# A change to a kernel

A Trainium2 kernel in raw Bass. Each change is traced through the code before it is run; then its result is given, and at the end why.

## The inputs

From the reference program:

~~~python
D_MODEL = 1024
BATCH = 1
SEQ = 256
DEPTH = 2
N_EVEN = (DEPTH + 1) // 2
N_ODD = DEPTH // 2
D_PLE = 256
D_FF = 2816
EPS = 1e-6
N_NORMS = 5
NEG_BIG = -1e30
F_MIN = 1e-6
LB_MAX = 0.999
A_HEADS = 8
A_HEAD_DIM = 64
A_WIDTH = A_HEADS * A_HEAD_DIM
A_CHUNK = 128
B_HEADS = 4
B_KEY_DIM = 128
B_VAL_DIM = 128
B_KW = B_HEADS * B_KEY_DIM
B_VW = B_HEADS * B_VAL_DIM
B_CHUNK = 64
EVEN_IN = 2 * A_WIDTH + 2 * B_KW + 2 * B_VW
EVEN_OUT = A_WIDTH + B_VW
C_HEADS = 8
C_NOPE = 128
C_ROPE = 64
C_V = 128
C_QK = C_NOPE + C_ROPE
Q_LORA = 384
KV_LORA = 256
ODD_IN = Q_LORA + KV_LORA + C_ROPE
ATTN_BLOCK = 128
ROPE_THETA = 10000.0
ATTN_SCALE = C_QK ** -0.5
DEPTH_2 = 1
ATTN_HEADS = 6
ATTN_HEAD_DIM = 64
ATTN_WIDTH = ATTN_HEADS * ATTN_HEAD_DIM
MOBA_BLOCK = 256
MOBA_TOPK = 3
MOBA_QUERY_CHUNK = 64
SSD_HEADS = 6
SSD_HEAD_DIM = 64
SSD_WIDTH = SSD_HEADS * SSD_HEAD_DIM
SSD_GROUPS = 2
SSD_STATE = 128
SSD_CONV = 4
SSD_CHUNK = 128
XBC_WIDTH = SSD_WIDTH + 2 * SSD_GROUPS * SSD_STATE
def setup_inputs(seed=0):
    out = dict(first_inputs(seed))
    for name, value in second_inputs(seed + 1).items():
        if name != "x":
            out[name + "_2"] = value
    return out
def setup_inputs(seed=0):
    import zlib
    import numpy as np
    out = dict(_drawn_inputs(seed))
    spreads = {}
    factors = {'gmlp_v_norm': 8.0,
     'gmlp_b_s': 8.0,
     'hgrn_out_norm': 8.0,
     'mla_q_a_norm': 8.0,
     'mla_kv_a_norm': 8.0,
     'mla_q_norm': 8.0,
     'mla_k_norm': 8.0,
     'conv_b_2': 7.12,
     'd_skip_2': 23.657,
     'ssd_norm_2': 15.111,
     'norm_ffn_2': 2.918,
     'norm_mix_2': 3.086,
     'dt_bias_2': 2.812,
     'a_log_2': 3.428,
     'pool_scale_2': 8.0}
    for name, (base, spread) in spreads.items():
        noise = np.random.default_rng([zlib.crc32(name.encode()), seed]).standard_normal(out[name].shape)
        drawn = base * np.exp(spread * noise) if base else spread * noise
        out[name] = __import__('jax').numpy.asarray(drawn.astype(out[name].dtype))
    for name, factor in factors.items():
        out[name] = (out[name] * factor).astype(out[name].dtype)
    return out
~~~

## The kernel

This version passes the check below. Parts that the changes do not touch are left out, as marked.

~~~python
import math
from contextlib import ExitStack
import concourse.bass as bass
from concourse import mybir
class Steps:
    def __init__(self, sem, names, calls=1):
        self.sem, self.names, self.calls, self.said = sem, names, calls, 0
    def after(self, name, call=0):
        return call * len(self.names) + self.names.index(name) + 1
    def done(self, instruction, name, call=0):
        self.said += 1
        assert self.said == self.after(name, call), (name, self.names[(self.said - 1) % len(self.names)])
        instruction.then_inc(self.sem, 1)
def build_block(nc, io, out):
    f32, f32r, i32 = mybir.dt.float32, mybir.dt.float32r, mybir.dt.int32
    ALU, ACT, AX = mybir.AluOpType, mybir.ActivationFunctionType, mybir.AxisListType
    P = 128
    T, D = io["x"].shape[1:]
    TT = T // P
    KT = D // P
    FF = io["ffn_w_gate"].shape[3]
    HC = 256
    NCH = FF // HC
# ... lines 24 to 30 stand in the diff
    base, total = [], 0
    for name in PLAN:
        base.append(total)
        total += SLOTS_OF[name]
    FEATURES_OF = {"ffn": [KT], "even": [KT, KT], "ple": [2, KT], "mla": [KT, 5, KT], "hybrid": [KT, KT]}
    features_base, banks_so_far, calls_so_far = [], 0, 0
    call_base, bank_base = [], []
# ... lines 38 to 44 left out
            calls_so_far += c > 0 and name == "even"
    GAINS, MIX2, FFN2, QA, KVA, BS, LB, QN, KN = 0, 80, 88, 96, 99, 101, 109, 113, 114
    ROWS_A = 115
    CONVW, CONVB, ROWS_B = 0, 28, 35
    with ExitStack() as stack:
        def sb(name, shape, dt=f32):
# ... lines 51 to 59 stand in the diff
        htl = sb("htl", [P, KT, T], f32r)
        silu_g = sb("silu_g", [P, TT, HC])
        prod = sb("prod", [P, TT, HC])
        prod_h = sb("prod_h", [P, 2, T], f32r)
        prod_l = sb("prod_l", [P, 2, T], f32r)
        r_diag = silu_g[:, 0, :].rearrange("p (t n) -> p t n", t=TT)
        ident = sb("ident", [P, P])
        rows_a = sb("rows_a", [P, P])
        rows_b = sb("rows_b", [P, P])
        cols = sb("cols", [P, ROWS_A])
        conv_cols = sb("conv_cols", [P, ROWS_B])
        r_row = sb("r_row", [P, T])
        ones = sb("ones", [P, P])
        mean_sq = sb("mean_sq", [P, TT])
        rstd = sb("rstd", [P, TT])
        minus_half = sb("minus_half", [P, 16])
        gain_row = sb("gain_row", [P, D])
        vnorm = sb("vnorm", [P, 512])
        onorm = sb("onorm", [P, 128])
        qk_norm = sb("qk_norm", [P, 2, 64])
        ssd_gain = sb("ssd_gain", [P, 384])
        pool_gain = sb("pool_gain", [P, 256])
        dt_bias = sb("dt_bias", [P, 6])
        a_log = sb("a_log", [P, 6])
        d_skip = sb("d_skip", [P, 6])
        inv_freq = sb("inv_freq", [P, 32])
        pos_i = sb("pos_i", [P, TT], i32)
        lb = sb("lb", [P, 3, 4])
        arena = sb("arena", [P, 20552])
# ... lines 89 to 91 left out
        raw_loaded = [sem(f"raw_loaded{r}") for r in range(RING)]
        high_ready = sem("high_ready")
        split_ready = sem("split_ready")
        weights_used = sem("weights_used")
# ... lines 96 to 111 left out
        silu_ready = sem("silu_ready")
        prod_ready = sem("prod_ready")
        prod_turned = sem("prod_turned")
        prod_high = sem("prod_high")
        prod_low = sem("prod_low")
# ... lines 117 to 121 left out
            def __init__(self, s):
                self.sem, self.n = s, 0
            def __call__(self, eng, instruction):
                self.n += 1
                instruction.then_inc(self.sem, 1)
                eng.wait_ge(self.sem, self.n)
# ... lines 128 to 134 stand in the diff
        def raw_view(n, k, w):
            return raw[:, n % RING, 0:k * w].rearrange("p (k n) -> p k n", k=k)
        width = [SLOT] * total
        for s, name in enumerate(PLAN):
            if name == "mla":
                width[base[s] + 2] = 8 * 192
# ... lines 141 to 146 left out
        def split_high(act, n):
            act.wait_ge(raw_loaded[n % RING], 32 * (n // RING + 1))
            if n >= RING:
                act.wait_ge(weights_used, n - RING + 1)
            nc.scalar.activation(wh[:, n % RING, 0:width[n]], raw[:, n % RING, 0:width[n]], ACT.Copy)\
              .then_inc(high_ready, 1)
        def split_low(dve, n):
            dve.wait_ge(high_ready, n + 1)
            nc.vector.tensor_tensor(wl[:, n % RING, 0:width[n]], raw[:, n % RING, 0:width[n]],
                                    wh[:, n % RING, 0:width[n]].bitcast(f32), ALU.subtract)\
              .then_inc(split_ready, 1)
        class Ahead:
            def __init__(self, split):
                self.split, self.n = split, 0
            def through(self, eng, n):
                while self.n <= min(n, total - 1):
                    self.split(eng, self.n)
                    self.n += 1
            def before(self, eng, n):
                self.through(eng, n + RING - 1)
        act_ahead, dve_ahead = Ahead(split_high), Ahead(split_low)
        def take_slot(pe, n):
            pe.wait_ge(split_ready, n + 1)
        def product(o, xh, xl, a, b, first, last):
            nc.tensor.matmul(o, xh, b, start=first, stop=False)
            nc.tensor.matmul(o, xh, a, start=False, stop=False)
            return nc.tensor.matmul(o, xl, a, start=False, stop=last)
        def by_rows(outs, k, n, kk, w, first, last, off=0, cols_n=None):
            c = cols_n or w
            a, b = wh[:, n % RING, kk * w + off:kk * w + off + c], wl[:, n % RING, kk * w + off:kk * w + off + c]
            for tt in range(TT):
                m = product(outs[tt], hth[:, k, tt * P:(tt + 1) * P], htl[:, k, tt * P:(tt + 1) * P], a, b, first, last)
            return m
        def by_columns(o, k, n, kk, w, off, first, last):
            c = kk * w + off
            a, b = wh[:, n % RING, c:c + P], wl[:, n % RING, c:c + P]
            nc.tensor.matmul(o, b, hth[:, k, :], start=first, stop=False)
            nc.tensor.matmul(o, a, hth[:, k, :], start=False, stop=False)
            return nc.tensor.matmul(o, a, htl[:, k, :], start=False, stop=last)
        def project_out(pe, s, c, n, by_halves=True, rest=None, order=(0, 1, 2, 3)):
            for j in range(4):
                take_slot(pe, n + j)
                turned_by(pe, s, c, j + 1)
                pieces = [(kk, half, tt) for kk in range(2) for half in range(2) for tt in range(TT)]
                if j == 3:
                    pieces.sort(key=lambda v: v[1] if by_halves else v[2])
                for i, (kk, half, tt) in enumerate(pieces):
                    k, at = 2 * order[j] + kk, kk * D + half * 512
                    m = product(bank(4 + 2 * tt + half), hth[:, k, tt * P:(tt + 1) * P], htl[:, k, tt * P:(tt + 1) * P],
                                wh[:, (n + j) % RING, at:at + 512], wl[:, (n + j) % RING, at:at + 512], j + kk == 0, j + kk == 4)
# ... lines 197 to 200 left out
                m.then_inc(weights_used, 1)
        def load_square(sp, n, w, order=(0, 1, 2, 3)):
            v = w.rearrange("(k p) n -> p k n", p=P)
            for s, b in enumerate(order):
                load_slot(sp, n + s, [(raw_view(n + s, 2, D)[:, j:j + 1, :], v[:, 2 * b + j:2 * b + j + 1, :])
                                      for j in range(2)])
        def load_columns(sp, n, w, c0, c):
            v = w.rearrange("(k p) n -> p k n", p=P)
            for s in range(2):
                load_slot(sp, n + s, [(raw_view(n + s, 4, c)[:, 2 * j:2 * j + 2, :],
                                       v[:, 4 * s + 2 * j:4 * s + 2 * j + 2, c0:c0 + c]) for j in range(2)])
        def rows_product(pe, n, outs, first_of=None, halfway=None):
            for half in range(2):
                take_slot(pe, n + half)
                for kk in range(4):
                    if first_of is not None and kk % 2 == 0:
                        turned_by(pe, first_of, 0, 2 * half + kk // 2 + 1)
                    m = by_rows(outs, 4 * half + kk, n + half, kk, 512, half + kk == 0, half + kk == 4)
                m.then_inc(weights_used, 1)
                if half == 0 and halfway is not None:
                    halfway()
        def columns_product(pe, n, outs, w, first_of=None):
            for half in range(2):
                take_slot(pe, n + half)
                for kk in range(4):
                    if first_of is not None and kk % 2 == 0:
                        turned_by(pe, first_of, 0, 2 * half + kk // 2 + 1)
                    for j, o in enumerate(outs):
                        m = by_columns(o, 4 * half + kk, n + half, kk, w, j * P, half + kk == 0, half + kk == 4)
                m.then_inc(weights_used, 1)
        def turn_bank(b, n_k, src, to):
            for k in range(2 * b, min(2 * b + 2, n_k)):
                for tt in range(TT):
                    at = (k % 2) * T + tt * P
                    m = nc.tensor.transpose(ps[:, to, at:at + P], src[:, tt, k * P:(k + 1) * P], ident[:, :])
            m.then_inc(turned, 1)
        def turn_x(pe, s, b, to):
# ... lines 238 to 241 left out
            turn_bank(b, KT, x, to)
        def turn_act(act, s, c, n_k, gain=None, banks=(0, 1, 2, 3), dst=None, part=None, order=(0, 1, 2, 3)):
            dst = hth if dst is None else dst
            for i in range(*(part or (0, (n_k + 1) // 2))):
                b = order[i]
                act.wait_ge(turned, bank_base[s][c] + i + 1)
                for k in range(2 * b, min(2 * b + 2, n_k)):
                    o = (k % 2) * T
                    g = 1.0 if gain is None else cols[:, gain + k:gain + k + 1]
                    m = nc.scalar.activation(dst[:, k, :], ps[:, banks[b], o:o + T], ACT.Copy, scale=g)
                m.then_inc(cols_high, 1)
        def turn_dve(dve, s, c, n_k, gain=None, banks=(0, 1, 2, 3), dst=None, dst_h=None, part=None, order=(0, 1, 2, 3)):
            dst = htl if dst is None else dst
            dst_h = hth if dst_h is None else dst_h
            for i in range(*(part or (0, (n_k + 1) // 2))):
                b = order[i]
                dve.wait_ge(cols_high, bank_base[s][c] + i + 1)
                for k in range(2 * b, min(2 * b + 2, n_k)):
                    o = (k % 2) * T
                    g = 1.0 if gain is None else cols[:, gain + k:gain + k + 1]
                    m = nc.vector.scalar_tensor_tensor(out=dst[:, k, :], in0=ps[:, banks[b], o:o + T], scalar=g,
                                                       in1=dst_h[:, k, :].bitcast(f32), op0=ALU.mult, op1=ALU.subtract)
# ... lines 264 to 266 left out
        def norm_act(act, s, gain, banks=(0, 1, 2, 3)):
            if gain is not None:
                turn_act(act, s, 0, KT, gain, banks, part=(0, 2))
                act_ahead.through(act, base[s] + 1)
# ... lines 271 to 284 left out
        def norm_dve(dve, s, gain, banks=(0, 1, 2, 3)):
            turn_dve(dve, s, 0, KT, gain, banks, part=(0, 2))
            dve_ahead.through(dve, base[s] + 1)
# ... lines 288 to 304 left out
        def add_result(dve, s, scale):
            dve_ahead.before(dve, base[s] + SLOTS_OF[PLAN[s]] - 1)
            for half in range(2):
                if half == 0:
                    dve.wait_ge(half_ready, len([p for p in PLAN[:s] if p != "ple"]) + 1)
                else:
                    dve.wait_ge(weights_used, base[s] + SLOTS_OF[PLAN[s]])
# ... lines 312 to 315 left out
        def ffn_load(sp, n, w_gate, w_up, w_down):
# ... lines 317 to 319 left out
            def gate_up(slot, half, c0):
                v = raw_view(slot, 4, 2 * HC)
                return [(v[:, :, 0:HC], g[:, 4 * half:4 * half + 4, bass.ds(c0, HC)]),
                        (v[:, :, HC:2 * HC], u[:, 4 * half:4 * half + 4, bass.ds(c0, HC)])]
            def down(slot, k0):
                v = raw_view(slot, 2, D)
# ... lines 326 to 337 stand in the diff
                m = by_rows([bank(b), bank(b + 1)], k, place, k % 4, 2 * HC, k == 0, k == KT - 1)
                if k % 4 == 3:
                    m.then_inc(weights_used, 1)
            def down(place, first, last, halfway=None):
                h, l = (last_h, last_l) if last else (prod_h, prod_l)
                pieces = [(kk, tt, half) for kk in range(2) for tt in range(TT) for half in range(2)]
                if last:
                    pieces.sort(key=lambda v: v[2])
                for i, (kk, tt, half) in enumerate(pieces):
                    at = kk * D + half * 512
                    m = product(bank(4 + 2 * tt + half), h[:, kk, tt * P:(tt + 1) * P], l[:, kk, tt * P:(tt + 1) * P],
                                wh[:, place % RING, at:at + 512], wl[:, place % RING, at:at + 512],
                                first and kk == 0, last and kk == 1)
                    if last and i == 3:
                        m.then_inc(half_ready, 1)
                    if halfway is not None and i == 3:
                        halfway()
                m.then_inc(weights_used, 1)
            def turn_product(b=2):
                for kk in range(2):
                    for tt in range(TT):
# ... lines 359 to 373 stand in the diff
            if s == 0:
                turn_x(pe, s, 2, FFN_BANKS[2])
                turn_x(pe, s, 3, FFN_BANKS[3])
            take_slot(pe, n)
            for b in range(4):
                turned_by(pe, s, 0, b + 1)
                if b == 2:
                    take_slot(pe, n + 1)
                for k in (2 * b, 2 * b + 1):
                    gate_up(n + b // 2, k)
# ... lines 384 to 386 left out
            for half in range(2):
                take_slot(pe, n + 2 + half)
                for kk in range(4):
                    gate_up(n + 2 + half, 4 * half + kk, 2)
                if half == 0:
                    pe.wait_ge(prod_ready, f * NCH + 1)
                    turn_product(0)
            pe.wait_ge(prod_low, f * NCH + 1)
            take_slot(pe, n + 4)
# ... lines 396 to 403 stand in the diff
            c = NCH - 1
            for half in range(2):
                take_slot(pe, n + 3 * c - 1 + half)
                for kk in range(4):
                    gate_up(n + 3 * c - 1 + half, 4 * half + kk)
            pe.wait_ge(prod_low, c + f * NCH)
            take_slot(pe, n + 3 * c + 1)
            down(n + 3 * c + 1, False, False, turn_last)
            pe.wait_ge(prod_low, (f + 1) * NCH)
# ... lines 413 to 488 stand in the diff
        last_h, last_l = hth[:, KT - 2:KT, :], htl[:, KT - 2:KT, :]
        FFN_GAIN = [GAINS, GAINS + 2 * KT, GAINS + 5 * KT, GAINS + 7 * KT, FFN2]
        fs = {s: PLAN[:s].count("ffn") for s in range(len(PLAN))}
        ple_gate = Steps(sem("ple_act"), ["sigmoid0", "sigmoid1", "squares0", "squares1"], 2)
        ple_vector = Steps(sem("ple_dve"), ["product0", "product1"], 2)
        ple_rstd = Steps(sem("ple_pool"), ["rstd0", "rstd1"], 2)
        p_loaded = sem("p_loaded")
        tile_ready = sem("tile_ready")
        p_rows = arena[:, 0:TT * HC].rearrange("p (t n) -> p t n", t=TT)
# ... lines 498 to 502 left out
        def ple_load(sp, s, l):
            n = base[s]
            v = io["ple_w_proj"][l].rearrange("(k p) n -> p k n", p=P)
            load_slot(sp, n, [(raw_view(n, 2, D)[:, j:j + 1, :], v[:, j:j + 1, :]) for j in range(2)])
            load_square(sp, n + 1, io["ple_w_gate"][l])
        PLE_BANKS = (4, 6, 5, 7)
        def ple_pe(pe, s, l):
# ... lines 510 to 516 left out
            for kk in range(2):
                for tt in range(TT):
                    for half in range(2):
                        c = kk * D + half * 512
                        m = product(bank(2 * tt + half), prod_h[:, kk, tt * P:(tt + 1) * P], prod_l[:, kk, tt * P:(tt + 1) * P],
                                    wh[:, n % RING, c:c + 512], wl[:, n % RING, c:c + 512], kk == 0, kk == 1)
            m.then_inc(weights_used, 1)
            turned_by(pe, s, 1, 4)
            project_out(pe, s, 1, n + 1, by_halves=False)
        def ple_act(act, s, l):
# ... lines 527 to 530 left out
            turn_act(act, s, 0, 2, dst=prod_h)
# ... lines 532 to 534 left out
            act_ahead.before(act, n + 4)
            for tt in range(TT):
                if tt == 0:
                    act.wait_ge(tile_ready, l + 1)
                else:
                    act.wait_ge(weights_used, n + 5)
# ... lines 541 to 553 left out
        def ple_dve(dve, s, l):
            n = base[s]
            turn_dve(dve, s, 0, 2, dst=prod_l, dst_h=prod_h)
            turn_dve(dve, s, 1, KT, GAINS + (5 * l + 3) * KT, PLE_BANKS)
            dve_ahead.before(dve, n + 4)
# ... lines 559 to 583 left out
        def scaled_rows(dst, b, func, w=512):
            for tt in range(TT):
                m = nc.scalar.activation(dst[:, tt, :], bank(b + tt, w), func, scale=rstd[:, tt:tt + 1])
# ... lines 587 to 625 left out
        EV_ACT = Steps(sem("even_act"), ["sigmoid", "log", "exp_km", "exp_mid", "exp_b", "exp_ke", "exp_gap", "exp_last", "v", "w_cols",
                                         "av", "u", "keys", "g", "o_copied", "o_squared"])
        EV_DVE = Steps(sem("even_dve"), ["f", "floor", "cum", "diff_mid", "diff_end", "diff_gap", "diff_last", "queries", "keys0",
                                         "decayed", "v_squares", "keys1", "v_normed", "gate", "states", "masked", "o_squares"])
# ... lines 630 to 641 left out
        def even_pe(pe, s):
            n = base[s]
            def scores(h):
                pe.wait_ge(EV_POOL.sem, EV_POOL.after("kd_zeros"))
                pe.wait_ge(EV_DVE.sem, EV_DVE.after(f"keys{h // 2}"))
# ... lines 647 to 659 left out
            pe.wait_ge(EV_DVE.sem, EV_DVE.after("f"))
            rows_product(pe, n + 4, [bank(4), bank(5)])
            pe.wait_ge(EV_POOL.sem, EV_POOL.after("w_masked"))
            pe.wait_ge(EV_DVE.sem, EV_DVE.after("queries"))
            for h in range(AH):
                m = nc.tensor.transpose(ps[:, 2 + h // 4, (h % 4) * P:(h % 4 + 1) * P], e_w[:, h, :], ident[:, :])
            EV_PE.done(m, "w_turned")
            rows_product(pe, n + 6, [bank(6), bank(7)])
            scores(0)
            scores(1)
            pe.wait_ge(EV_ACT.sem, EV_ACT.after("w_cols"))
            for tt in range(TT):
                for h in range(H):
                    m = nc.tensor.transpose(ps[:, 1 + tt, h * P:(h + 1) * P], e_last[:, h, tt * P:(tt + 1) * P], ident[:, :])
            EV_PE.done(m, "keys_turned")
            pe.wait_ge(EV_ACT.sem, EV_ACT.after("v"))
            rows_product(pe, n + 8, [bank(4), bank(5)])
            scores(2)
            pe.wait_ge(EV_ACT.sem, EV_ACT.after("av"))
            rows_product(pe, n + 10, [bank(6), bank(7)])
# ... lines 680 to 687 left out
            pe.wait_ge(EV_DVE.sem, EV_DVE.after("v_normed"))
# ... lines 689 to 693 left out
            pe.wait_ge(EV_DVE.sem, EV_DVE.after("masked"))
# ... lines 695 to 713 left out
        def even_act(act, s):
# ... lines 715 to 718 left out
            act_ahead.before(act, n + 1)
            act.wait_ge(EV_DVE.sem, EV_DVE.after("f"))
            EV_ACT.done(nc.scalar.activation(e_f, e_f, ACT.Sigmoid), "sigmoid")
            act_ahead.before(act, n + 2)
            act.wait_ge(EV_DVE.sem, EV_DVE.after("floor"))
            EV_ACT.done(nc.scalar.activation(e_last, e_f, ACT.Ln), "log")
            act_ahead.before(act, n + 3)
            act.wait_ge(EV_DVE.sem, EV_DVE.after("diff_mid"))
# ... lines 727 to 729 left out
            act.wait_ge(EV_DVE.sem, EV_DVE.after("diff_end"))
            EV_ACT.done(nc.scalar.activation(e_ke, e_ke, ACT.Exp), "exp_ke")
            act.wait_ge(EV_DVE.sem, EV_DVE.after("diff_gap"))
            EV_ACT.done(nc.scalar.activation(e_gap, e_gap, ACT.Exp), "exp_gap")
            act.wait_ge(EV_DVE.sem, EV_DVE.after("diff_last"))
            EV_ACT.done(nc.scalar.activation(e_last, e_last, ACT.Exp), "exp_last")
            act_ahead.before(act, n + 4)
            act_ahead.before(act, n + 5)
            rms(act, s)
            act.wait_ge(weights_used, n + 6)
            EV_ACT.done(scaled_rows(e_v, 4, ACT.Copy), "v")
            act.wait_ge(EV_PE.sem, EV_PE.after("w_turned"))
            EV_ACT.done(nc.scalar.activation(e_wt, ps[:, 2:4, :], ACT.Copy), "w_cols")
            act_ahead.before(act, n + 7)
            act.wait_ge(weights_used, n + 8)
            EV_ACT.done(scaled_rows(e_av, 6, ACT.Gelu_apprx_tanh), "av")
            act_ahead.before(act, n + 9)
            act.wait_ge(weights_used, n + 10)
            EV_ACT.done(scaled_rows(e_u, 4, ACT.Gelu_apprx_tanh), "u")
            act.wait_ge(EV_PE.sem, EV_PE.after("keys_turned"))
            EV_ACT.done(nc.scalar.activation(e_keys, ps[:, 1:3, :], ACT.Copy), "keys")
            act_ahead.before(act, n + 11)
            act.wait_ge(weights_used, n + 12)
            EV_ACT.done(scaled_rows(e_g, 6, ACT.Silu), "g")
            act.wait_ge(EV_PE.sem, EV_PE.after("o"))
            EV_ACT.done(nc.scalar.activation(e_o, ps[:, 6:8, :], ACT.Copy), "o_copied")
            act.wait_ge(EV_DVE.sem, EV_DVE.after("v_squares"))
# ... lines 757 to 759 left out
            act_ahead.before(act, n + 12)
            turn_act(act, s, 1, KT, part=(2, 4))
            act_ahead.before(act, n + 15)
        def even_pool(pool, s):
# ... lines 764 to 769 left out
            pool.wait_ge(EV_DVE.sem, EV_DVE.after("cum"))
# ... lines 771 to 776 left out
            pool.wait_ge(EV_DVE.sem, EV_DVE.after("v_squares"))
            pool_link(pool, nc.gpsimd.tensor_scalar(e_ss, e_ss, 1.0 / AD, EPS, ALU.mult, ALU.add))
            EV_POOL.done(nc.gpsimd.tensor_tensor(e_rs, e_ss, minus_half[:, 0:16], ALU.pow), "v_rstd")
            pool.wait_ge(EV_DVE.sem, EV_DVE.after("o_squares"))
            pool_link(pool, nc.gpsimd.tensor_scalar(e_os, e_os, 1.0 / P, EPS, ALU.mult, ALU.add))
            EV_POOL.done(nc.gpsimd.tensor_tensor(e_or, e_os, minus_half[:, 0:8], ALU.pow), "o_rstd")
        def even_dve(dve, s):
# ... lines 784 to 786 left out
            dve_ahead.before(dve, n + 1)
            rms_row(dve, 0, 0)
            dve.wait_ge(weights_used, n + 2)
            EV_DVE.done(nc.vector.tensor_tensor(e_f, ps[:, 4:8, 0:T], repeated(r_row[:, :], 1, H), ALU.mult), "f")
# ... lines 791 to 795 left out
            EV_DVE.done(nc.vector.tensor_scalar(e_f, e_f, 1e-6, None, ALU.max), "floor")
            dve_ahead.before(dve, n + 2)
            dve.wait_ge(EV_ACT.sem, EV_ACT.after("log"))
            dve.wait_ge(EV_POOL.sem, EV_POOL.after("reset"))
            EV_DVE.done(nc.vector.tensor_tensor_scan(flat(e_b), e_reset, flat(e_last), 0.0, ALU.mult, ALU.add), "cum")
            dve.wait_ge(EV_DVE.sem, EV_DVE.after("cum"))
            b8 = flat(e_b).rearrange("p (c s) -> p c s", s=SB)
            mid = repeated(b8[:, :, SB // 2 - 1], 2, SB)
            EV_DVE.done(nc.vector.tensor_tensor(flat(e_mid).rearrange("p (c s) -> p c s", s=SB), b8, mid, ALU.subtract), "diff_mid")
            end = repeated(b8[:, :, SB - 1], 2, SB)
            EV_DVE.done(nc.vector.tensor_tensor(e_ke.rearrange("p (c s) -> p c s", s=SB), end, b8, ALU.subtract), "diff_end")
            EV_DVE.done(nc.vector.tensor_tensor(e_gap, repeated(middles, 3, NB), repeated(ends, 2, NB), ALU.subtract), "diff_gap")
            b64 = flat(e_b).rearrange("p (c s) -> p c s", s=BC)
            EV_DVE.done(nc.vector.tensor_tensor(flat(e_last).rearrange("p (c s) -> p c s", s=BC), repeated(lasts, 2, BC), b64,
                                                ALU.subtract), "diff_last")
            dve_ahead.before(dve, n + 3)
# ... lines 812 to 819 left out
            dve.wait_ge(weights_used, n + 4)
            nc.vector.tensor_tensor(e_q0, e_q0, ps[:, 0:4, 0:T], ALU.mult)
            EV_DVE.done(nc.vector.tensor_tensor(e_qm, e_mid, ps[:, 0:4, 0:T], ALU.mult), "queries")
            def keys(pair):
# ... lines 824 to 835 left out
                EV_DVE.done(m, f"keys{pair}")
            dve_ahead.before(dve, n + 4)
            keys(0)
            dve.wait_ge(EV_ACT.sem, EV_ACT.after("exp_last"))
            EV_DVE.done(nc.vector.tensor_tensor(e_last, e_last, e_k, ALU.mult), "decayed")
            dve_ahead.before(dve, n + 7)
            dve.wait_ge(EV_ACT.sem, EV_ACT.after("av"))
            dve_link(dve, nc.vector.tensor_tensor(e_sq, e_av.rearrange("p t n -> p (t n)"), e_av.rearrange("p t n -> p (t n)"), ALU.mult))
            EV_DVE.done(nc.vector.tensor_reduce(e_ss, e_sq.rearrange("p (n d) -> p n d", d=AD), AX.X, ALU.add), "v_squares")
# ... lines 845 to 848 left out
            EV_DVE.done(nc.vector.tensor_tensor(e_av, e_av, repeated(vnorm[:, :], 1, TT), ALU.mult), "v_normed")
            dve_ahead.before(dve, n + 9)
            dve_ahead.before(dve, n + 11)
            dve.wait_ge(EV_ACT.sem, EV_ACT.after("g"))
            g8 = e_g.rearrange("p t n -> p (t n)").rearrange("p (n d) -> p n d", d=P)
            EV_DVE.done(nc.vector.tensor_tensor(g8, g8, repeated(onorm[:, :], 1, 8), ALU.mult), "gate")
# ... lines 855 to 863 left out
            EV_DVE.done(m, "states")
            dve.wait_ge(EV_POOL.sem, EV_POOL.after("zeros"))
            EV_DVE.done(nc.vector.copy_predicated(e_scores, e_mask.bitcast(i32), bank(0).rearrange("p (n t) -> p n t", t=BC)), "masked")
# ... lines 867 to 873 left out
            dve_ahead.before(dve, n + 12)
            dve.wait_ge(EV_ACT.sem, EV_ACT.after("o_copied"))
            dve.wait_ge(EV_DVE.sem, EV_DVE.after("gate"))
            dve_link(dve, nc.vector.tensor_tensor(e_o, e_o, e_g, ALU.mult))
            dve.wait_ge(EV_ACT.sem, EV_ACT.after("o_squared"))
            EV_DVE.done(nc.vector.tensor_reduce(e_os, e_sq.rearrange("p (n d) -> p n d", d=P), AX.X, ALU.add), "o_squares")
# ... lines 880 to 886 left out
        class Attention:
# ... lines 888 to 930 left out
            def act(self, act):
# ... lines 932 to 938 left out
                for h in range(self.heads):
                    act.wait_ge(self.pe_done.sem, self.pe_done.after(f"turned{h}"))
                    self.act_done.done(nc.scalar.activation(self.probs_t[h % 2], bank(6 + h % 2, 3 * P), ACT.Copy), f"columns{h}")
# ... lines 942 to 1018 left out
        def mla_load(sp, s):
# ... lines 1020 to 1022 left out
            load_slot(sp, n + 2, [(raw_view(n + 2, 8, 192)[:, 4 * j:4 * j + 4, :], v[:, 4 * j:4 * j + 4, 512:704]) for j in range(2)])
            v = io["mla_w_kv_b"][0].rearrange("(k p) n -> p k n", p=P)
            for c in range(2):
                load_slot(sp, n + 3 + c, [(raw_view(n + 3 + c, 2, D)[:, j:j + 1, :], v[:, j:j + 1, c * D:(c + 1) * D])
                                          for j in range(2)])
            v = io["mla_w_q_b"][0].rearrange("(k p) n -> p k n", p=P)
            for c in range(3):
                load_slot(sp, n + 5 + c, [(raw_view(n + 5 + c, 3, 512)[:, a:b, :], v[:, a:b, c * 512:(c + 1) * 512])
# ... lines 1031 to 1033 left out
        def mla_pe(pe, s):
# ... lines 1035 to 1041 left out
            m.then_inc(weights_used, 1)
# ... lines 1043 to 1048 left out
            for c in range(2):
# ... lines 1050 to 1055 left out
                m.then_inc(weights_used, 1)
            for c in range(3):
# ... lines 1058 to 1064 left out
                m.then_inc(weights_used, 1)
            def turn(src, first_bank):
                for h in range(MH):
                    for tt in range(TT):
                        at = (h % 2) * T + tt * P
                        m = nc.tensor.transpose(ps[:, first_bank + h // 2, at:at + P], src[:, tt, h, 0:NOPE], ident[:, :])
                return m
            def turn_rope(src, first_bank):
                for h in range(MH // 2):
                    for tt in range(TT):
                        at = (h % 2) * T + tt * P
                        m = nc.tensor.transpose(ps[:, first_bank + h // 2, at:at + P],
                                                src[:, tt, 2 * h:2 * h + 2, :].rearrange("p h d -> p (h d)"), ident[:, :])
# ... lines 1078 to 1101 left out
        def mla_act(act, s):
# ... lines 1103 to 1107 left out
            act_ahead.before(act, n + 1)
            act.wait_ge(weights_used, n + 2)
            ML_ACT.done(scaled_rows(m_c[:, :, 0:512], 4, ACT.Copy), "c0")
            act_ahead.before(act, n + 2)
            act.wait_ge(weights_used, n + 3)
            scaled_rows(m_c[:, :, 512:640], 6, ACT.Copy, 128)
            for tt in range(TT):
                m = nc.scalar.activation(m_kr[:, tt, :], ps[:, 6 + tt, 128:192], ACT.Copy, scale=rstd[:, tt:tt + 1])
# ... lines 1116 to 1124 left out
            act_ahead.before(act, n + 3)
            act.wait_ge(weights_used, n + 4)
            kv = ps[:, 4:8, :].rearrange("p b n -> p (b n)").rearrange("p (t h d) -> p t h d", t=TT, h=4)
            for dst, part in ((m_k, slice(0, NOPE)), (m_v, slice(NOPE, 2 * NOPE))):
                for tt in range(TT):
                    m = nc.scalar.activation(dst[:, tt, 0:4, :], kv[:, tt, :, part], ACT.Copy, scale=m_crs[:, TT + tt:TT + tt + 1])
# ... lines 1131 to 1133 left out
            act_ahead.before(act, n + 4)
# ... lines 1135 to 1137 left out
            for c in range(3):
                act_ahead.before(act, n + 5 + c)
                act.wait_ge(weights_used, n + 6 + c)
                o = slice(c * 512, (c + 1) * 512)
                for tt in range(TT):
                    m = nc.scalar.activation(q[:, tt, o], bank(Q_BANKS[c] + tt), ACT.Copy, scale=m_crs[:, tt:tt + 1])
# ... lines 1144 to 1178 left out
        def mla_dve(dve, s):
# ... lines 1180 to 1230 left out
            dve.wait_ge(weights_used, n + 5)
# ... lines 1232 to 1315 left out
        def hybrid_pe(pe, s):
# ... lines 1317 to 1323 left out
            for half in range(2):
# ... lines 1325 to 1327 left out
                m.then_inc(weights_used, 1)
# ... lines 1329 to 1406 left out
        def hybrid_act(act, s):
# ... lines 1408 to 1412 left out
            act.wait_ge(weights_used, n + 6)
# ... lines 1414 to 1422 left out
            act.wait_ge(weights_used, n + 8)
# ... lines 1424 to 1432 left out
            act.wait_ge(weights_used, n + 10)
# ... lines 1434 to 1439 left out
            act.wait_ge(weights_used, n + 12)
# ... lines 1441 to 1475 left out
        def hybrid_dve(dve, s):
# ... lines 1477 to 1497 left out
            dve.wait_ge(weights_used, n + 2)
# ... lines 1499 to 1504 left out
            dve.wait_ge(weights_used, n + 4)
# ... lines 1506 to 1521 left out
            src = h_p
            for g in range(4):
                dst, w = h_sum[g % 2], 2 ** g
# ... lines 1525 to 1529 left out
                src = dst
# ... lines 1531 to 1621 left out
        def load_rows(q, which):
            for dst, at, v in which:
                q.dma_start(dst[at:at + v.shape[0], :], v).then_inc(rows_loaded, 16)
        def load_repeated(q):
            q.dma_start(pos_i[:, :], io["positions"].rearrange("o (t p) -> p (o t)", p=P),
                        allow_slow_non_contiguous=True).then_inc(params_loaded, 16)
            for dst, v in ((vnorm[:, :], io["gmlp_v_norm"].rearrange("o h d -> o (h d)")), (onorm[:, :], io["hgrn_out_norm"]),
# ... lines 1629 to 1631 left out
                q.dma_start(dst, v.partition_broadcast(P)).then_inc(params_loaded, 16)
# ... lines 1633 to 1690 left out
        def _(act):
            load_rows(act, PARAM_ROWS[0:6])
            act.wait_ge(cols_turned, 1)
            nc.scalar.activation(cols[:, :], ps[:, 3, 0:ROWS_A], ACT.Copy).then_inc(cols_ready, 1)
            nc.scalar.activation(conv_cols[:, :], ps[:, 3, P:P + ROWS_B], ACT.Copy).then_inc(cols_ready, 1)
# ... lines 1696 to 1715 left out
        def _(dve):
            dve.wait_ge(cols_ready, 2)
            dve.wait_ge(consts_ready, 2)
            nc.vector.tensor_tensor(lb[:, 0, :], cols[:, LB:LB + 4], cols[:, LB:LB + 4], ALU.subtract).then_inc(lb_steps, 1)
# ... lines 1720 to 1776 left out
~~~

## The check

Each version is built for the chip and then run in the instruction-level simulator with its race detector on. The run must end, and the outputs must be finite and agree with the reference within bounds. A version can fail by a data race, a semaphore race, a deadlock, NaN or inf, wrong values, a read of memory that it has not written, or a refusal by the build. The simulator fills memory that was never written with NaN and refuses most reads of bytes that still belong to an earlier tile.

## Change 1, to the kernel above

~~~diff
--- before.py
+++ after.py
@@ -24,7 +24,9 @@
     EPS = 1e-6
     assert T == 256 and D == 1024 and FF % HC == 0
     SLOT = 2048
-    RING = 3
+    RING = 4
+    LEAD = RING - 3
+    UNROLL = 4
     FFN_SLOTS = 3 * NCH
     PLAN = ["ffn", "even", "ffn", "ple", "ffn", "mla", "ffn", "ple", "hybrid", "ffn"]
     SLOTS_OF = {"ffn": FFN_SLOTS, "even": 16, "ple": 5, "mla": 12, "hybrid": 16}
@@ -51,9 +53,10 @@
             return stack.enter_context(nc.sbuf_tensor(name, shape, dt))
         def sem(name):
             return stack.enter_context(nc.semaphore(name))
-        raw = sb("raw", [P, RING, SLOT])
+        with nc.sbuf_tensor("raw", [P, RING, SLOT], f32) as raw:
+            pass
+        wl = sb("wl", [P, RING, SLOT], f32r)
         wh = sb("wh", [P, RING, SLOT], f32r)
-        wl = sb("wl", [P, RING, SLOT], f32r)
         x = sb("x_rows", [P, TT, D])
         xn = sb("xn", [P, TT, D])
         hth = sb("hth", [P, KT, T], f32r)
@@ -128,7 +131,7 @@
         act_link, dve_link, pool_link = Chain(act_chain), Chain(dve_chain), Chain(pool_chain)
         def load_slot(sp, n, pieces):
             if n >= RING:
-                sp.wait_ge(split_ready, n - RING + 1)
+                sp.wait_ge(weights_used, n - RING + 1)
             assert len(pieces) == 2
             for dst, src in pieces:
                 sp.dma_start(dst, src).then_inc(raw_loaded[n % RING], 16)
@@ -326,12 +329,17 @@
                 return [(v[:, j:j + 1, :], d[:, bass.ds(k0 + j, 1), :]) for j in range(2)]
             for j in range(2):
                 load_slot(sp, n + j, gate_up(n + j, j, 0))
-            with sp.Fori(0, NCH - 1) as i:
+            for i in range(2):
                 for j in range(3):
-                    sp.wait_ge(split_ready, i * 3 + (n + 2 + j - RING + 1))
-                    pieces = gate_up(n + 2 + j, j, i * HC + HC) if j < 2 else down(n + 4, i * 2)
-                    for dst, src in pieces:
-                        sp.dma_start(dst, src).then_inc(raw_loaded[(n + 2 + j) % RING], 16)
+                    load_slot(sp, n + 2 + 3 * i + j, gate_up(n + 2 + 3 * i + j, j, i * HC + HC) if j < 2 else down(n + 4 + 3 * i, i * 2))
+            with sp.Fori(0, (NCH - 3) // UNROLL) as it:
+                for i in range(2, 2 + UNROLL):
+                    for j in range(3):
+                        m = n + 2 + 3 * i + j
+                        sp.wait_ge(weights_used, it * (3 * UNROLL) + (m - RING + 1))
+                        pieces = gate_up(m, j, it * (UNROLL * HC) + (i + 1) * HC) if j < 2 else down(m, it * (2 * UNROLL) + 2 * i)
+                        for dst, src in pieces:
+                            sp.dma_start(dst, src).then_inc(raw_loaded[m % RING], 16)
             load_slot(sp, n + FFN_SLOTS - 1, down(n + FFN_SLOTS - 1, 2 * (NCH - 1)))
         def ffn_pe(pe, n, s, f):
             def gate_up(place, k, b=0):
@@ -359,15 +367,16 @@
                         at = kk * T + tt * P
                         m = nc.tensor.transpose(ps[:, b, at:at + P], prod[:, tt, kk * P:(kk + 1) * P], ident[:, :])
                 m.then_inc(prod_turned, 1)
-            def chunk(c, first):
+            def chunk(it, c):
                 for half in range(2):
-                    pe.wait_ge(split_ready, c * 3 + (n + half))
+                    m = n + 3 * c - 1 + half
+                    pe.wait_ge(split_ready, it * (3 * UNROLL) + (m + 1))
                     for kk in range(4):
-                        gate_up(n + 2 + half, 4 * half + kk)
-                pe.wait_ge(prod_low, c + f * NCH)
-                pe.wait_ge(split_ready, c * 3 + (n + 2))
-                down(n + 4, first, False)
-                pe.wait_ge(prod_ready, c + (f * NCH + 1))
+                        gate_up(m, 4 * half + kk)
+                pe.wait_ge(prod_low, it * UNROLL + (c + f * NCH))
+                pe.wait_ge(split_ready, it * (3 * UNROLL) + (n + 3 * c + 2))
+                down(n + 3 * c + 1, False, False)
+                pe.wait_ge(prod_ready, it * UNROLL + (c + f * NCH + 1))
                 turn_product()
             turn_x(pe, s, 0, FFN_BANKS[0])
             turn_x(pe, s, 1, FFN_BANKS[1])
@@ -396,8 +405,9 @@
             down(n + 4, True, False)
             pe.wait_ge(prod_ready, f * NCH + 2)
             turn_product()
-            with pe.Fori(2, NCH - 1) as c:
-                chunk(c, False)
+            with pe.Fori(0, (NCH - 3) // UNROLL) as it:
+                for c in range(2, 2 + UNROLL):
+                    chunk(it, c)
             def turn_last():
                 pe.wait_ge(prod_ready, (f + 1) * NCH)
                 turn_product()
@@ -413,76 +423,76 @@
             take_slot(pe, n + FFN_SLOTS - 1)
             down(n + FFN_SLOTS - 1, False, True)
         def ffn_act(act, n, s, f):
-            def silu(used, b=0):
-                act.wait_ge(weights_used, used)
+            def silu(c, b=0, it=0):
+                act.wait_ge(weights_used, it * (3 * UNROLL) + (n + 3 * c + (1 if c else 2)))
                 for tt in range(TT):
                     nc.scalar.activation(silu_g[:, tt, :], ps[:, b + tt, 0:HC], ACT.Silu, scale=rstd[:, tt:tt + 1]).then_inc(silu_ready, 1)
-            def high(c, b=2, to=prod_h):
-                act.wait_ge(prod_turned, c + (f * NCH + 1))
+            def high(c, b=2, to=prod_h, it=0):
+                act.wait_ge(prod_turned, it * UNROLL + (c + f * NCH + 1))
                 nc.scalar.activation(to[:, :, :], bank(b).rearrange("p (k t) -> p k t", k=2), ACT.Copy)\
                   .then_inc(prod_high, 1)
-            def split(c, j):
-                r = (n + j) % RING
-                act.wait_ge(raw_loaded[r], c * 32 + 32 * ((n + j) // RING + 1))
-                act.wait_ge(weights_used, c * 3 + (n + j - RING + 1))
-                nc.scalar.activation(wh[:, r, :], raw[:, r, :], ACT.Copy).then_inc(high_ready, 1)
+            def split(it, m):
+                act.wait_ge(raw_loaded[m % RING], it * (32 * 3 * UNROLL // RING) + 32 * (m // RING + 1))
+                act.wait_ge(weights_used, it * (3 * UNROLL) + (m - RING + 1))
+                nc.scalar.activation(wh[:, m % RING, :], raw[:, m % RING, :], ACT.Copy).then_inc(high_ready, 1)
             norm_act(act, s, FFN_GAIN[f], FFN_BANKS)
-            act_ahead.through(act, n + 3)
+            act_ahead.through(act, n + 3 + LEAD)
             rms(act, s)
-            silu(n + 2)
-            act_ahead.through(act, n + 4)
+            silu(0)
+            act_ahead.through(act, n + 4 + LEAD)
             high(0, 0)
-            act_ahead.through(act, n + 5)
-            silu(n + 4, 2)
-            act_ahead.through(act, n + 6)
+            act_ahead.through(act, n + 5 + LEAD)
+            silu(1, 2)
+            act_ahead.through(act, n + 6 + LEAD)
             high(1)
-            with act.Fori(2, NCH - 1) as c:
-                split(c, 1)
-                split(c, 2)
-                silu(c * 3 + (n + 1))
-                split(c, 3)
-                high(c)
+            with act.Fori(0, (NCH - 3) // UNROLL) as it:
+                for c in range(2, 2 + UNROLL):
+                    split(it, n + 3 * c + 1 + LEAD)
+                    split(it, n + 3 * c + 2 + LEAD)
+                    silu(c, it=it)
+                    split(it, n + 3 * c + 3 + LEAD)
+                    high(c, it=it)
             act_ahead.n += 3 * (NCH - 3)
-            act_ahead.through(act, n + FFN_SLOTS - 1)
-            silu(n + 3 * (NCH - 1) + 1)
-            act_ahead.through(act, n + FFN_SLOTS)
+            act_ahead.through(act, n + FFN_SLOTS - 1 + LEAD)
+            silu(NCH - 1)
+            act_ahead.through(act, n + FFN_SLOTS + LEAD)
             high(NCH - 1, to=last_h)
             act_ahead.before(act, n + FFN_SLOTS - 1)
         def ffn_dve(dve, n, s, f):
-            def multiply(c, b=0):
+            def multiply(c, b=0, it=0):
                 for tt in range(TT):
-                    dve.wait_ge(silu_ready, c * TT + (f * NCH * TT + tt + 1))
+                    dve.wait_ge(silu_ready, it * (TT * UNROLL) + (c * TT + f * NCH * TT + tt + 1))
                     m = nc.vector.scalar_tensor_tensor(out=prod[:, tt, :], in0=ps[:, b + tt, HC:2 * HC], scalar=rstd[:, tt:tt + 1],
                                                        in1=silu_g[:, tt, :], op0=ALU.mult, op1=ALU.mult)
                 m.then_inc(prod_ready, 1)
-            def low(c, b=2, to=prod_l, high=prod_h):
-                dve.wait_ge(prod_high, c + (f * NCH + 1))
+            def low(c, b=2, to=prod_l, high=prod_h, it=0):
+                dve.wait_ge(prod_high, it * UNROLL + (c + f * NCH + 1))
                 nc.vector.tensor_tensor(to[:, :, :], bank(b).rearrange("p (k t) -> p k t", k=2),
                                         high[:, :, :].bitcast(f32), ALU.subtract).then_inc(prod_low, 1)
-            def split(c, j):
-                r = (n + j) % RING
-                dve.wait_ge(high_ready, c * 3 + (n + j + 1))
-                nc.vector.tensor_tensor(wl[:, r, :], raw[:, r, :], wh[:, r, :].bitcast(f32), ALU.subtract)\
+            def split(it, m):
+                dve.wait_ge(high_ready, it * (3 * UNROLL) + (m + 1))
+                nc.vector.tensor_tensor(wl[:, m % RING, :], raw[:, m % RING, :], wh[:, m % RING, :].bitcast(f32), ALU.subtract)\
                   .then_inc(split_ready, 1)
             norm_dve(dve, s, FFN_GAIN[f], FFN_BANKS)
-            dve_ahead.through(dve, n + 3)
+            dve_ahead.through(dve, n + 3 + LEAD)
             multiply(0)
-            dve_ahead.through(dve, n + 4)
+            dve_ahead.through(dve, n + 4 + LEAD)
             low(0, 0)
-            dve_ahead.through(dve, n + 5)
+            dve_ahead.through(dve, n + 5 + LEAD)
             multiply(1, 2)
-            dve_ahead.through(dve, n + 6)
+            dve_ahead.through(dve, n + 6 + LEAD)
             low(1)
-            with dve.Fori(2, NCH - 1) as c:
-                split(c, 1)
-                split(c, 2)
-                multiply(c)
-                split(c, 3)
-                low(c)
+            with dve.Fori(0, (NCH - 3) // UNROLL) as it:
+                for c in range(2, 2 + UNROLL):
+                    split(it, n + 3 * c + 1 + LEAD)
+                    split(it, n + 3 * c + 2 + LEAD)
+                    multiply(c, it=it)
+                    split(it, n + 3 * c + 3 + LEAD)
+                    low(c, it=it)
             dve_ahead.n += 3 * (NCH - 3)
-            dve_ahead.through(dve, n + FFN_SLOTS - 1)
+            dve_ahead.through(dve, n + FFN_SLOTS - 1 + LEAD)
             multiply(NCH - 1)
-            dve_ahead.through(dve, n + FFN_SLOTS)
+            dve_ahead.through(dve, n + FFN_SLOTS + LEAD)
             low(NCH - 1, to=last_l, high=last_h)
             add_result(dve, s, 0.5 if f < 4 else 1.0)
         FFN_BANKS = (2, 3, 4, 6)
~~~

### Trace

1. The hunks, in order.
 - Constants: `RING` 3 to 4, `LEAD = 1`, `UNROLL = 4`. Touches every `% RING` index, `raw_loaded[r]`, and `before`.
 - Buffers: `raw` is opened and closed at once, then `wl` of the same shape is allocated, then `wh`.
 - `load_slot`: the wait goes from `split_ready` to `weights_used`, value `n - RING + 1`.
 - `ffn_load`: two peeled chunks, then `Fori(0, (NCH - 3) // UNROLL)` with four chunks inside.
 - `ffn_pe`: `chunk(it, c)` with slot `m = n + 3 * c - 1 + half`, and a new loop.
 - `ffn_act` and `ffn_dve`: new arguments `it`, `LEAD` added to the `through` calls, `split(it, m)`.

2. Where do `raw` and `wl` lie? `raw` is `[P, 4, 2048]` f32, 32768 bytes a partition. Its context closes before `wl`, with the same 32768 bytes, is allocated. The first allocation after a release takes the released bytes if the allocator works as a stack, which the evident design needs. Then `raw[:, r, :]` and `wl[:, r, :]` are the same bytes, and the subtraction becomes in place. Space: the three rings were 3 × 24576 = 73728 bytes; now 32768 + 32768 = 65536, a decrease. The handle `raw` is used after its release; nothing printed forbids that, and the bytes belong to a live tensor, `wl`.

3. Is the in-place subtraction legal and right? `split_low` is `tensor_tensor(wl, raw, wh.bitcast(f32), subtract)`. Output and first input coincide exactly, element for element. The Trainium skill warns about overlapping operands in the 2-port modes, where one half is written while the other is read; it also says `tensor_tensor` has no 2-port mode, and the overlap here has no shift. Both inputs start at partition 0. The f32r operand of the matmul is still written under the name `wl` by the Vector engine. Closed.

4. Who still needs the old raw bytes when they are overwritten? ACT reads `raw` in `split_high` and then increments `high_ready`; the Vector engine waits `high_ready >= n + 1` before it writes. So ACT's read is ordered before the in-place write. PE reads `wl` after `split_ready >= n + 1`. Closed.

5. Can the next load overwrite a low part in use? Load of slot m waits `weights_used >= m - 3`. `weights_used` gains one per slot, in slot order, on the last matmul of a slot, so m - 3 means slot m - 4 was consumed. The Trainium skill says that matmuls complete in program order, so the earlier reads are done too. Slot m - 4 is the previous owner of `m % 4`. The old wait on `split_ready` would have been too early for aliased bytes; the new one covers it. `wh` is guarded by ACT's own wait of the same value. The sum on `raw_loaded[m % 4]`: the next pair of DMAs is issued only after the previous 32 were waited for (through ACT, the Vector engine and PE), so no wait can be met by the wrong pair. Closed.

6. Loop counts. `FF = 2816`, `HC = 256`, so `NCH = 11`, `FFN_SLOTS = 33`, and (11 - 3) // 4 = 2 trips of c = 2..5, that is chunks 2..9. Nothing is dropped. One trip is 12 slots, a multiple of 4, so the static index `m % RING` stays right in trip 1. Each ring position is loaded three times a trip: 3 × 32 = 96, and `32 * 3 * UNROLL // RING` = 96.

7. SP by hand, base n. Slots n, n+1 hold chunk 0. i = 0 loads n+2, n+3 (columns 256) and down n+4 (rows block 0). i = 1 loads n+5..n+7, column 512, down block 2. Trip 0, i = 2: m = n+8, n+9 at column 768, down n+10 at block 4, first wait n+5. Trip 1, i = 5: m is n+17 in code and n+29 in fact, column 1024 + 1536 = 2560 = 10 × 256; down n+31 at block 8 + 10 = 18, which is chunk 9. Then n+32 at block 20. The expected layout, gates of chunk c at n+3c-1 and down of c-1 at n+3c+1, holds.

8. PE by hand. Trip 0, c = 2: m = n+5, n+6, waits `split_ready` n+6, n+7; `prod_low` 2 + 11f; wait n+8, then `down(n+7)`; `prod_ready` 3 + 11f. Trip 1, c = 2 (chunk 6): waits n+18, n+19, with actual slots n+17, n+18; `prod_low` 6; down slot n+19. Trip 1, c = 5 (chunk 9): down n+28. The tail takes n+29, n+30, n+31, n+32 unchanged. The local `m` of `chunk` is separate from that of `gate_up`. Closed.

9. ACT by hand. `through(n+4)` waits for n+1; `silu(0)` for n+2; `through(n+5)` for n+2; `silu(1, 2)` for n+4, after `through(n+6)` needing n+3; `through(n+7)` needs n+4. The passing code needed the same values for the slots one lower. In the loop c = 2: splits n+8 (needs n+5), n+9 (n+6), `silu` n+7, split n+10 (n+7), `high` at `prod_turned` 3 + 11f. PE reaches n+7 after its gates of chunk 2, so each wait has its source. Last trip c = 5 splits n+31. `act_ahead.n` is n+8 + 24 = n+32; `through(n+33)` does n+32 and n+33, needing n+30; `silu(10)` n+31; `through(n+34)` n+31; `before(n+32)` gives n+35 and n+32. All are met by the tail's increments.

10. Vector engine. `multiply`: `it * 8 + 2c + 22f + tt + 1`, with two `silu_ready` a chunk, four chunks a trip: right. `low`: `it * 4 + c + 11f + 1`: right. `split`: `high_ready` `it * 12 + m + 1`: right. The order of splits mirrors ACT's. Banks 0 and 2 are as before. Closed.

11. Does the larger ring upset the other stages? `before(n)` now goes through n+3, whose split waits n+3-4+1 = n; with ring 3 it went through n+2 and waited n. Every `before` therefore demands the same `weights_used` value. The unchanged `through(base[s] + 1)` demands less. Slots of the next stage split early use `width[n]`, so a narrow slot such as mla's 1536 is not read past its data; the loops use full width only on ffn slots n+8..n+31, always full.

12. Could the loads deadlock? Load m now waits the very value that ACT's split of m waits, so the split chain gains no condition. The remaining place is other work on SP's queue: a load queued behind slot m and needed to consume slot m-4 would make a cycle. `p_loaded` is the candidate, but its issuing line is left out; `ple_load` prints only weights. Nothing printed makes a cycle.

13. Weighing. No fault was followed to a failure. The riskiest access is the DMA into `raw` over a live `wl` slot, closed by `sp.wait_ge(weights_used, n - RING + 1)` and its unrolled copy. What stays open is the use of a released handle and the hidden order on SP. The forecast is a pass.

Verdict before the run: it passes the check (chance of passing: 80 in 100).

### Result

The version failed with a data race.

~~~text
RaceCondition: Single-core race (core 0)
READ(arena) without proper synchronization with prior op WRITE(arena) which is DVE instruction #131, but this READ is only synchronized with DVE instructions through #130.
Prior Instruction I-3077 : DVE TensorTensor wait:S[even_act]>=8 out=[dt.float32@arena_set+5120:[[20552, 128], [1, 1024]]] in=[dt.float32@arena_set+5120:[[20552, 128], [1, 1024]], dt.float32@arena_set+1024:[[20552, 128], [1, 1024]]] op=AluOpType.mult  update:S[even_dve]++1
Current Instruction I-5457 :  PE Matmult wait:S[even_act]>=10 out=[dt.float32@ps_set+512:[[4096, 128], [1, 128]]] in=[dt.float32@ident_set:[[128, 128], [1, 128]], dt.float32@arena_set+5120:[[20552, 128], [1, 128]]] start_tensor_calc=True stop_tensor_calc=True is_transpose=True tile_size=(128, 128) tile_position=(0, 0) 
~~~

## Trying a fix

The message names PE's transpose of `e_last` (arena+5120) for `keys_turned`, unordered behind DVE instruction #131, the multiplication marked `decayed`; PE knows DVE only through #130. PE waits for `w_cols`, and `scores(0)`, `scores(1)` for `keys0`, never for `decayed`. With `RING` 3, DVE's `before(dve, n + 4)` stopped at slot n+6, so slot n+7's split followed `decayed`, and `take_slot(pe, n + 7)` carried the order. `RING = 4` makes that call reach n+7, before `keys(0)` and `decayed`. The repair tried here waits for `decayed` itself. The `halfway` hook of the n+6 product sits where the old order did, so ACT's `av` write, behind `weights_used` n+8, regains it too. Other printed `even_pe` uses have explicit waits.

~~~diff
--- before.py
+++ after.py
@@ -675,5 +675,5 @@
                 m = nc.tensor.transpose(ps[:, 2 + h // 4, (h % 4) * P:(h % 4 + 1) * P], e_w[:, h, :], ident[:, :])
             EV_PE.done(m, "w_turned")
-            rows_product(pe, n + 6, [bank(6), bank(7)])
+            rows_product(pe, n + 6, [bank(6), bank(7)], halfway=lambda: pe.wait_ge(EV_DVE.sem, EV_DVE.after("decayed")))
             scores(0)
             scores(1)
~~~

The wait orders the multiplication before slot n+7's product and the transposes behind it. It adds no cycle among printed lines: `decayed` needs `exp_last`, which ACT issues before its n+6 wait, and DVE's splits up to n+7 need only `weights_used` n+4. The ring, aliasing and unrolling stay. The main risk is the same lost order in left-out lines of the `mla` and `hybrid` stages, where splits also moved one slot earlier and this first message could hide it. Chance of passing: 57 in 100.

The patched version passed the check.

The pass confirms the lost order in the even stage, and the `mla` and `hybrid` stages raised no fault; the patched version was not run on a chip. The patch cures the fault but adds more order than the transposes need: slot n+7's matmuls, which do not read `e_last`, now wait for `"decayed"`, so the overlap that the larger ring allowed there is given up. Whether ACT's `av` write needs the order rests on left-out lines.

## Why change 1 failed

The rule that decides the case is in the Trainium skill's overview: engines run in parallel and synchronize only through semaphores, so PE's read of `e_last` needs a wait that proves `"decayed"`. Before the change the wait in `take_slot` for slot n+7 proved it by position. At that point `e_last` holds the exponentials that `"exp_last"` wrote, and `"decayed"` multiplies them by `e_k`. A chip therefore could transpose the bare factors, or a mix of factors and finished products. Whether its timing does so was not run.

The trace in hindsight. Step 11 went wrong. It tested the larger ring by the `weights_used` value alone: "Every `before` therefore demands the same `weights_used` value". That is true, but it answers only whether the splits can proceed. It never asked which Vector instructions each split comes after, so it assumed that no consumer relied on a split's place in the queue.

The printed code would have pointed to the loss, though part of `scores` is left out and only the message settles that no wait there covers `"decayed"`: list `even_dve` in program order from `before(dve, n + 4)` to `before(dve, n + 7)`, mark slot n+7 under each ring size, then look for a PE wait on `"decayed"` before the transposes of `e_last`. Step 12 likewise looked only for cycles.

A slip in step 8: the `prod_low` value for chunk 6 is 6 + 11f, not 6. Step 13's open matters, the released handle and SP's order, were not what failed, and the patched version passes with both as they were.

To carry over. When a change makes an engine run its prefetch work earlier, relist that engine's program order and, for each consumer waiting on the prefetch semaphore, check which other reads and writes that wait used to cover by position, also for engines ordered behind that consumer, and whether some wait still covers them.
